# A change to a kernel

A Trainium2 kernel in raw Bass for eight cores. Each change is traced through the code before it is run; then its result is given, and at the end why.

## The inputs

From the reference program:

~~~python
D_MODEL = 2048
BATCH = 4
SEQ = 4096
DEPTH = 1
N_DIFF_HEADS = 6
HEAD_DIM = 128
V_HEAD_DIM = 2 * HEAD_DIM
ATTN_QK_WIDTH = N_DIFF_HEADS * 2 * HEAD_DIM
ATTN_V_WIDTH = N_DIFF_HEADS * V_HEAD_DIM
LAYER_INDEX = 1
LAMBDA_INIT = 0.8 - 0.6 * math.exp(-0.3 * (LAYER_INDEX - 1))
Q_BLOCK = 128
ROPE_THETA = 500000.0
ROT_DIM = HEAD_DIM // 4
N_FOURIER_GROUPS = 4
FOURIER_GROUP_DIM = 128
FOURIER_WIDTH = N_FOURIER_GROUPS * FOURIER_GROUP_DIM
Q_END = ATTN_QK_WIDTH
K_END = Q_END + ATTN_QK_WIDTH
V_END = K_END + ATTN_V_WIDTH
F_END = V_END + FOURIER_WIDTH
GA_END = F_END + D_MODEL
GF_END = GA_END + D_MODEL
IN_WIDTH = GF_END
D_FF = ((8 * D_MODEL // 3 + 255) // 256) * 256
RMS_EPS = 1e-5
kernel_name = "gated_diffattn_fnet_hybrid_block"
def setup_inputs(seed: int = 0) -> dict:
    key = jax.random.key(seed)
    ks = jax.random.split(key, 16)
    f32 = jnp.float32
    def dense(k, fan_in, fan_out):
        return jax.random.normal(k, (fan_in, fan_out), f32) * fan_in ** -0.5
    return {
        "x": jax.random.normal(ks[0], (BATCH, SEQ, D_MODEL), f32),
        "g_mix": 1.0 + 0.02 * jax.random.normal(ks[1], (D_MODEL,), f32),
        "w_in": dense(ks[2], D_MODEL, IN_WIDTH),
        "lambda_q1": 0.1 * jax.random.normal(ks[3], (HEAD_DIM,), f32),
        "lambda_k1": 0.1 * jax.random.normal(ks[4], (HEAD_DIM,), f32),
        "lambda_q2": 0.1 * jax.random.normal(ks[5], (HEAD_DIM,), f32),
        "lambda_k2": 0.1 * jax.random.normal(ks[6], (HEAD_DIM,), f32),
        "g_subln": 1.0 + 0.02 * jax.random.normal(ks[7], (V_HEAD_DIM,), f32),
        "w_attn_branch": dense(ks[8], ATTN_V_WIDTH, D_MODEL),
        "w_four_branch": dense(ks[9], FOURIER_WIDTH, D_MODEL),
        "w_out": dense(ks[10], D_MODEL, D_MODEL),
        "g_ffn": 1.0 + 0.02 * jax.random.normal(ks[11], (D_MODEL,), f32),
        "w_gate": dense(ks[12], D_MODEL, D_FF),
        "w_up": dense(ks[13], D_MODEL, D_FF),
        "w_down": dense(ks[14], D_FF, D_MODEL),
        "g_final": 1.0 + 0.02 * jax.random.normal(ks[15], (D_MODEL,), f32),
    }
~~~

## The kernel

This version passes the check below. Parts that the changes do not touch are left out, as marked.

~~~python
import contextlib
import math
import numpy as np
import ml_dtypes
import concourse.bass as bass
import concourse.mybir as mybir
from concourse.bass_utils import run_bass_kernel_spmd
F32 = mybir.dt.float32
BF16 = mybir.dt.bfloat16
AF = mybir.ActivationFunctionType
ALU = mybir.AluOpType
AX = mybir.AxisListType
D = 2048
S_FULL = 4096
T_OWN = 2048
NH = 6
# ... lines 17 to 22 left out
EPS = 1e-5
ROPE_THETA = 500000.0
K1 = 1024
BASE = 16512
# ... lines 27 to 34 left out
    def mark(self, *key):
        self.n += self.step
        self.counts[(self.name, key)] = self.n
        self.counts[(self.name, 'end')] = self.n
        return self.sem, self.step
    def when(self, *key):
        if self.final:
            return self.sem, self.counts[(self.name, key)]
        return self.sem, 1
    def end(self):
        if self.final:
            return self.sem, self.counts[(self.name, 'end')]
        return self.sem, 1
# ... lines 48 to 51 left out
    def wait_ge(self, sem, value):
        if self.met.get(sem.name, 0) < value:
            self.met[sem.name] = value
            self.eng.wait_ge(sem, value)
# ... lines 56 to 61 left out
    def take(self, name, shape, dt):
        size = (4 if dt == F32 else 2) * int(np.prod(shape[1:]))
        off = self.at
        self.at += (size + 31) // 32 * 32
        assert self.at <= self.hi, (name, self.at)
        return self.nc.alloc_sbuf_tensor_at(self.tag + name, shape, dt, offset=BASE + off)
FORM_STEPS = 41
def projection_plan():
    pair = [(2 * i, 2 * i + 1) for i in range(34)]
    qkv, gate, kv = pair[:18], pair[18:], pair[6:18]
# ... lines 72 to 89 left out
    for P, (lo, hi) in ((1, w1), (2, w2), (3, w3)):
        slots = [(i, s) for i in range(lo, hi) for s in range(4) if order[i][0] == 'u']
        for s in range(FORM_STEPS):
            at_slot.setdefault(slots[s * len(slots) // FORM_STEPS], []).append((P, s))
    uses = []
# ... lines 95 to 99 left out
    def bank(key):
# ... lines 101 to 103 left out
    for i, (kd, P, m) in enumerate(order):
# ... lines 105 to 114 left out
        else:
# ... lines 116 to 129 left out
            nxt = bool(nu) and order[nu[0]][2] != m
# ... lines 131 to 152 left out
HOP = {0: 0, 1: 1, 2: 1, 3: 0}
# ... lines 154 to 163 left out
def projection_stage(g):
    nc, sig, dsig, pb = g.nc, g.sig, g.dsig, g.pb
    entries, uses, loads, last_use = projection_plan()
# ... lines 167 to 200 left out
    copied = sig("copied")
# ... lines 202 to 204 left out
    def bank_free(use):
        key = uses[use]
        if key[0] == 'f':
            return evicted.when('f', *key[1:])
        _, i, b = key
        e = entries[i]
        if b == 1:
            return summed.when(i, 'x7')
        if b == 2:
            return summed.when(i, 'y6')
        if b == 3:
            return summed.when(i, 'r3') if e['rope'] else evicted.when(i, 'o3')
        return evicted.when(i, 'o4')
    def out_free(n):
        return stored[n % 4].when(n - 4)
    def dest(m, P):
        c0 = P * 1024
# ... lines 222 to 232 left out
    def pe(e, w):
        def form(steps):
            for P, s in steps:
# ... lines 236 to 241 left out
                for j in range(2):
                    ins = e.matmul(pb[6 + j][:], lhsT=onesb[:], rhs=sqb[s % 2][:, j * 512:(j + 1) * 512], start=s == 0, stop=s == 15, skip_group_check=True)
                ins.then_inc(*sq_sum.mark(P, s))
        def prod(u, n, b, first):
            P, i = u['P'], u['i']
            use = u['bank'][b]
# ... lines 248 to 260 left out
            for k in range(8):
                w.wait_ge(*formed.when(P, k, c))
                ins = e.matmul(pb[use % 6][:], lhsT=lhs(k), rhs=hop[HOP[P]][:, c, k, :], start=first and k == 0, stop=k == 7, skip_group_check=True)
            ins.then_inc(*product.mark(i, n))
        for u in entries:
            P, i = u['P'], u['i']
            form(u['pre'])
            if u['kind'] == 'f':
                for t in range(2):
                    for q in range(2):
                        sl = slice((t * 2 + q) * 128, (t * 2 + q + 1) * 128)
                        use = u['bank'][t][q]
                        if use >= 6:
                            w.wait_ge(*bank_free(use - 6))
                        for k in range(16):
# ... lines 276 to 279 left out
                            ins = e.matmul(pb[use % 6][:], lhsT=hop[HOP[P]][:, c, k % 8, sl], rhs=wview(wi % 6)[:, k % 4, :], start=k == 0, stop=k == 15)
# ... lines 281 to 297 left out
    def act(e, w):
        def form(steps):
            for P, s in steps:
                if s == 16:
# ... lines 302 to 304 left out
                    for j in range(2):
                        sl = slice(j * 512, (j + 1) * 512)
                        e.activation(out=acc[0][:, sl], in_=pb[6 + j][:], func=AF.Ln, scale=1.0 / D, bias=epb[:, 0:1]).then_inc(*r_act.mark('ln', P, j))
                    for j in range(2):
                        sl = slice(j * 512, (j + 1) * 512)
# ... lines 310 to 364 left out
    def dve(e, w):
# ... lines 366 to 419 left out
        def rope(src, P, j, dst, i, tag, tail):
            sl = slice(j * 512, (j + 1) * 512)
# ... lines 422 to 439 left out
        for u in entries:
# ... lines 441 to 451 left out
            nxt = u['next_w']
            w.wait_ge(*product.when(i, 4))
            w.wait_ge(*copied.when(i))
            e.tensor_tensor(out=X[:], in0=B[4][:], in1=X[:], op=ALU.add).then_inc(*summed.mark(i, 'x4'))
# ... lines 456 to 460 left out
            e.tensor_tensor(out=Y[:], in0=B[1][:], in1=X[:], op=ALU.add).then_inc(*summed.mark(i, 'y1'))
# ... lines 462 to 480 left out
            if u['rope'] or u['kind2'] == 'g':
                e.tensor_tensor(out=X[:], in0=B[1][:], in1=X[:], op=ALU.add).then_inc(*summed.mark(i, 'x7'))
# ... lines 483 to 485 left out
            else:
                if n1 >= 4:
                    w.wait_ge(*out_free(n1))
                e.tensor_tensor(out=O1[:, 0:512], in0=B[1][:], in1=X[:], op=ALU.add).then_inc(*summed.mark(i, 'x7'))
            w.wait_ge(*product.when(i, 6))
            w.wait_ge(*summed.when(i, 'y2'))
            e.tensor_tensor(out=Y[:], in0=B[2][:], in1=Y[:], op=ALU.add).then_inc(*summed.mark(i, 'y6'))
            form(u['slots'][3])
    def pool(e, w):
        issued = [0]
        def issue(k):
            for _ in range(k):
# ... lines 498 to 501 left out
                kind, q, _ = loads[n]
                if n >= 6:
                    k0, _, i0 = loads[n - 6]
# ... lines 505 to 511 left out
                else:
                    e.dma_start(out=wr[n % 6][:], in_=g.w_z[q]).then_inc(*w_in[n % 6].mark(n))
# ... lines 514 to 582 left out
                e.dma_start(out=dst, in_=src).then_inc(*stored[n % 4].mark(n))
    return pe, act, dve, pool, sp
def head_rows(i):
    r = [(2 * (i // 4), (i % 4) * 16, 0, 16), (2 * (i // 4), 64 + (i % 4) * 16, 16, 16)]
    a = i * 96
    got = 0
    while got < 96:
        z, o = (a + got) // 128, (a + got) % 128
        n = min(128 - o, 96 - got)
        r.append((2 * z + 1 if z < 3 else 6 + z - 3, o, 32 + got, n))
        got += n
    return r
# ... lines 595 to 690 stand in the diff
    c_set = sig("c_set")
    lam_exp = sig("lam_exp")
    scored = sig("scored")
    exped = sig("exped")
    ratio = sig("ratio")
    mixed = sig("mixed")
    valued = sig("valued")
    gated = sig("gated")
    gcopied = sig("gcopied")
    copied = sig("o_copied")
    sqd = sig("sqd")
# ... lines 702 to 709 stand in the diff
    PART = [(0, 1536), (1536, 3072), (3072, 4096)]
    scale = 1.0 / math.sqrt(128.0)
    gates_done = {}
    for i in range(N + 1):
        for s in range(24):
            for a in slots[i][s]:
                if a[0] == 'g' and a[2] == 15:
                    gates_done.setdefault((i, s), []).append(a[1])
    def bank_free(key):
# ... lines 719 to 726 stand in the diff
            w.wait_ge(*s.end())
        def score(T):
            n, t = T // 6, T % 6
            c, part = t // 3, t % 3
# ... lines 731 to 743 stand in the diff
                o, k = a[1], a[2]
# ... lines 745 to 792 stand in the diff
        e.activation(out=lam_s[:, 2:4], in_=lam_s[:, 0:2], func=AF.Exp, scale=1.0).then_inc(*lam_exp.mark())
        for T in range(T_ALL):
            n, t = T // 6, T % 6
            c, part = t // 3, t % 3
            lo, hi = PART[part]
# ... lines 798 to 847 stand in the diff
            if i > 0:
                w.wait_ge(*o_out.when(i - 1))
            for j in range(2):
# ... lines 851 to 857 stand in the diff
        e.tensor_tensor(out=lam_w[:, 1, :], in0=lam_in[:, 2, :], in1=lam_in[:, 3, :], op=ALU.mult).then_inc(*c_set.mark('m1'))
        w.wait_ge(*c_set.when('m1'))
        e.reduce_sum(out=lam_s[:, 0:1], in_=lam_w[:, 0, :], axis=AX.X).then_inc(*c_set.mark('l0'))
        e.reduce_sum(out=lam_s[:, 1:2], in_=lam_w[:, 1, :], axis=AX.X).then_inc(*c_set.mark('lsum'))
        w.wait_ge(*lam_exp.when())
        e.tensor_tensor(out=lam_s[:, 4:5], in0=lam_s[:, 3:4], in1=lam_s[:, 2:3], op=ALU.subtract).then_inc(*c_set.mark('ld'))
        w.wait_ge(*c_set.when('ld'))
        e.tensor_scalar(out=lam_s[:, 5:6], in0=lam_s[:, 4:5], scalar1=-LAMBDA_INIT, scalar2=None, op0=ALU.add).then_inc(*c_set.mark('lam'))
        w.wait_ge(*c_set.when('lam'))
        late = []
        for T in range(T_ALL):
            i, s = T // 24, T % 24
            if T % 6 == 0 and T > 0:
                mix(T // 6 - 1)
# ... lines 872 to 892 stand in the diff
    def pool(e, w):
# ... lines 894 to 902 stand in the diff
                if i > 0 and j == 0:
# ... lines 904 to 911 stand in the diff
                square(i - 2)
            for s in range(24):
                for o in gates_done.get((i, s), []):
                    if o % 2 == 1 and nxt < 32:
                        load_weight(nxt)
                        nxt += 1
        square(N - 1)
    def sp(e, w):
# ... lines 920 to 935 stand in the diff
                w.wait_ge(*scored.when(24 * (i - 1) - 1))
            for c in range(2):
                for (m, o, p0, n) in head_rows(2 * h + c):
                    e.dma_start(out=qh[i % 2][p0:p0 + n, c, :], in_=g.q_scr[m, o:o + n, qb * 512:(qb + 1) * 512]).then_inc(*q_in[i % 2].mark(i))
        def transpose(n):
            i, qt = n // 4, n % 4
            if i >= 2:
# ... lines 943 to 949 stand in the diff
            scr = g.ga_raw if m < 16 else g.gf_raw
            e.dma_start(out=scr[j, :, m % 16, :], in_=go[o % 2][:]).then_inc(*g_out[o % 2].mark(o))
        def store(i):
            h, qb = i // 4, i % 4
            w.wait_ge(*normed.when(i))
            e.dma_start(out=g.oT_scr[qb, :, 2 * h:2 * h + 2, :], in_=on[:]).then_inc(*o_out.mark(i))
        load_k(0)
        load_q(0)
# ... lines 958 to 966 stand in the diff
            h = i // 4
            if T % 6 == 0 and T > 0:
                transpose(T // 6 - 1)
# ... lines 970 to 985 stand in the diff
            for o in gates_done.get((N, s), []):
                store_gate(o)
        store(N - 1)
    return pe, act, dve, pool, sp
def fourier_stage(g):
    nc, sig, dsig, pb = g.nc, g.sig, g.dsig, g.pb
    s_ = Space(nc, "d_", 0, 212832)
    fsb = s_.take("f", [128, 16, 512], BF16)
    tab = [[s_.take(f"t{i}{v}", [128, 16, 512], BF16) for v in range(2)] for i in range(2)]
    cdb = s_.take("cd", [128, 4, 128], BF16)
    cdf = s_.take("cdf", [128, 4, 128], F32)
    X = [s_.take(f"x{i}", [128, 4, 512], BF16) for i in range(2)]
    a2 = [s_.take(f"a{i}", [128, 2, 512], F32) for i in range(2)]
    yst = [s_.take(f"y{i}", [128, 2, 512], BF16) for i in range(2)]
    pab = pb[0:6]
    py = pb[6:8]
    f_in = dsig("f_in")
    cd_in = dsig("cd_in")
# ... lines 1004 to 1007 left out
    half = sig("half")
# ... lines 1009 to 1013 left out
    def pe(e, w):
        for s in g.stage_c_done:
            w.wait_ge(*s.end())
        for u, (rb, q) in enumerate(units):
            for v in range(2):
                for hf in range(2):
                    n = u * 4 + v * 2 + hf
                    w.wait_ge(*f_in.end())
                    w.wait_ge(*t_in[rb][v].end())
                    if n >= 6:
                        w.wait_ge(*folded.when((n - 6) // 4, (n - 6) // 2 % 2))
                    for k in range(8):
                        kk = hf * 8 + k
                        ins = e.matmul(pab[n % 6][:], lhsT=fsb[:, kk, q * 128:(q + 1) * 128], rhs=tab[rb][v][:, kk, :], start=k == 0, stop=k == 7)
                    ins.then_inc(*pos.mark(u, v, hf))
            for im in range(2):
                w.wait_ge(*cd_cast.end())
# ... lines 1031 to 1035 left out
    def act(e, w):
        for s in g.stage_c_done:
            w.wait_ge(*s.end())
        for u, (rb, q) in enumerate(units):
            for v in range(2):
# ... lines 1041 to 1044 left out
                e.copy(out=a2[u % 2][:, v, :], in_=pab[n % 6][:]).then_inc(*half.mark(u, v))
# ... lines 1046 to 1050 left out
    def dve(e, w):
        for s in g.stage_c_done:
            w.wait_ge(*s.end())
        w.wait_ge(*cd_in.end())
        e.tensor_copy(out=cdb[:], in_=cdf[:]).then_inc(*cd_cast.mark())
        for u, (rb, q) in enumerate(units):
            for v in range(2):
                n = u * 4 + v * 2
                w.wait_ge(*pos.when(u, v, 0))
                w.wait_ge(*half.when(u, v))
# ... lines 1061 to 1066 left out
    def sp(e, w):
        for s in g.stage_c_done:
            w.wait_ge(*s.end())
        for c0 in range(0, 16, 8):
            e.dma_start(out=fsb[:, c0:c0 + 8, :], in_=g.f_scr[c0 * 128:(c0 + 8) * 128, :].rearrange("(c p) n -> p c n", p=128)).then_inc(*f_in.mark(c0))
# ... lines 1072 to 1083 left out
def channel_stage(g):
    nc, sig, dsig, pb = g.nc, g.sig, g.dsig, g.pb
# ... lines 1086 to 1114 left out
    aT = at("a", 64 * K1, [128, 44, 1024], BF16)
# ... lines 1116 to 1125 left out
    v_in = [dsig(f"e_v_in{i}") for i in range(2)]
# ... lines 1127 to 1141 left out
    copied = sig("e_copied")
# ... lines 1143 to 1146 left out
    uses = {}
    frees = []
    def plan_use(key, signal, event):
        uses[key] = len(frees)
# ... lines 1151 to 1173 left out
    def bank(key):
        return pb[uses[key] % 8]
    def bank_free(key):
        signal, event = frees[uses[key] - 8]
        return signal.when(*event)
# ... lines 1179 to 1204 left out
    def pe(e, w):
# ... lines 1206 to 1212 left out
        for dc in range(16):
            w.wait_ge(*w_ready(('af', dc)))
            W = wslot(('af', dc))
            for tb in range(4):
# ... lines 1217 to 1219 left out
                for k in range(12):
                    ins = e.matmul(bank(('a', dc, tb))[:], lhsT=W[:, k, :], rhs=on_all[:, tb, k, :], start=k == 0, stop=k == 11)
# ... lines 1222 to 1224 left out
                for k in range(4):
                    ins = e.matmul(bank(('f', dc, tb))[:], lhsT=W[:, 12 + k, :], rhs=y_all[:, tb, k, :], start=k == 0, stop=k == 3)
                ins.then_inc(*product.mark('f', dc, tb))
        for i, (p, dc, j) in enumerate(seq):
# ... lines 1229 to 1231 left out
            for k in range(16):
                w.wait_ge(*merged.when('m', k, tb))
                ins = e.matmul(bank(('o', i))[:], lhsT=wslot(('o', p, dc))[:, k, :], rhs=mT[:, tb, k, :], start=k == 0, stop=k == 15)
# ... lines 1235 to 1240 left out
        def prod(hf, ff, n, b, first):
# ... lines 1242 to 1254 left out
            for k in range(8):
                w.wait_ge(*formed.when(hf, k, c))
                ins = e.matmul(bank((hf, ff, b))[:], lhsT=lhs[:, k, :], rhs=h_ops[:, c, k, :], start=first and k == 0, stop=k == 7, skip_group_check=True)
            ins.then_inc(*product.mark(hf, ff, n))
        for hf in range(2):
# ... lines 1260 to 1270 left out
            for dc in range(16):
                for j in range(2):
                    w.wait_ge(*bank_free(('d', hf, dc, j)))
                    for ff in range(44):
                        key = ('d', hf, dc, ff // 16)
                        w.wait_ge(*w_ready(key))
                        w.wait_ge(*summed.when(hf, ff, 'a1'))
                        ins = e.matmul(bank(('d', hf, dc, j))[:], lhsT=wslot(key)[:, ff % 16, :], rhs=aT[:, ff, j * 512:(j + 1) * 512], start=ff == 0, stop=ff == 43)
# ... lines 1279 to 1340 left out
    def dve(e, w):
# ... lines 1342 to 1423 left out
        for hf in range(2):
            w.wait_ge(*formed.when(hf, 7, 5))
            combine(hf, 0, (1, 5, 2, 7, 6))
            for ff in range(44):
# ... lines 1428 to 1450 left out
                e.tensor_tensor(out=X[:], in0=B[1][:], in1=X[:], op=ALU.add).then_inc(*summed.mark(hf, ff, 'x7'))
                w.wait_ge(*product.when(hf, ff, 6))
                w.wait_ge(*summed.when(hf, ff, 'y2'))
                e.tensor_tensor(out=Y[:], in0=B[2][:], in1=Y[:], op=ALU.add).then_inc(*summed.mark(hf, ff, 'y6'))
                w.wait_ge(*silu.when(hf, ff, 'x'))
                e.tensor_tensor(out=aT[:, ff, 0:512], in0=X[:], in1=B[4][:], op=ALU.mult).then_inc(*summed.mark(hf, ff, 'a0'))
                w.wait_ge(*summed.when(hf, ff, 'y6'))
                e.tensor_tensor(out=aT[:, ff, 512:1024], in0=Z[:], in1=Y[:], op=ALU.mult).then_inc(*summed.mark(hf, ff, 'a1'))
                if hf == 1 and 2 <= ff < 34:
                    finish(ff - 2)
            for dc in range(16):
                for j in range(2):
                    w.wait_ge(*product.when('d', hf, dc, j))
                    w.wait_ge(*v_in[j].when(hf, dc))
                    dst = vb[j][:] if hf == 0 else x3T[:, dc, j * 512:(j + 1) * 512]
                    e.tensor_tensor(out=dst, in0=bank(('d', hf, dc, j))[:], in1=vb[j][:], op=ALU.add).then_inc(*down.mark(hf, dc, j))
# ... lines 1467 to 1469 left out
        for j in range(2):
            for dc in range(16):
# ... lines 1472 to 1474 left out
                e.scalar_tensor_tensor(out=x3, in0=x3, scalar=g_fin_s[:, dc:dc + 1], in1=Rb[:, 2 + j, :], op0=ALU.mult, op1=ALU.mult).then_inc(*final.mark(32 + j * 16 + dc))
    def pool(e, w):
        for s in g.stage_d_done:
            w.wait_ge(*s.end())
        for n, (src, kn, key) in enumerate(wq):
            if n >= 6:
                old = wq[n - 6][2]
                if old[0] == 'af':
                    w.wait_ge(*product.when('f', old[1], 3))
                elif old[0] == 'o':
                    w.wait_ge(*product.when('o', slot_i(old[1], old[2], 1)))
                elif old[0] == 'd':
                    w.wait_ge(*product.when('d', old[1], old[2], 1))
                else:
                    w.wait_ge(*combined.when(comb_no(old[1], old[2], 6)))
                    w.wait_ge(*product.when(old[1], old[2], 3 if old[0] == 'g' else 4))
            e.dma_start(out=wr[n % 6][:, 0:kn, :], in_=src).then_inc(*w_in[n % 6].mark(n))
    def sp(e, w):
        for s in g.stage_d_done:
            w.wait_ge(*s.end())
# ... lines 1495 to 1538 left out
        for hf in range(2):
# ... lines 1540 to 1550 left out
            for dc in range(16):
                for j in range(2):
# ... lines 1553 to 1562 left out
                    e.dma_start(out=vb[j][:], in_=g.x2_scr[dc, tb]).then_inc(*v_in[j].mark(hf, dc))
# ... lines 1564 to 1573 left out
        w.wait_ge(*fin_out[0].end())
        w.wait_ge(*fin_out[1].end())
        w.wait_ge(*last_out.end())
# ... lines 1577 to 1579 left out
def program(counts, final):
# ... lines 1581 to 1583 left out
    def din(name, shape, dt=F32):
        return nc.dram_tensor(name, shape, dt, kind="ExternalInput").ap()
    def dscr(name, shape, dt):
        return nc.dram_tensor(name, shape, dt, kind="Internal").ap()
    g.xT = din("xT", [16, 128, S_FULL])
    g.w_z = din("w_z", [68, 128, 16, 128])
    g.w_f = din("w_f", [4, 128, 4, 512])
    g.w_af = din("w_af", [16, 128, 16, 128])
    g.w_o = din("w_o", [16, 128, 16, 128])
    g.w_gu = din("w_gu", [44, 128, 32, 128])
    g.w_dn = din("w_dn", [16, 128, 44, 128])
    g.g_mix = din("g_mix", [128, 16])
    g.sgn = din("sgn", [128, 1])
    g.g_ffn = din("g_ffn", [128, 16])
    g.g_final = din("g_final", [128, 16])
    g.g_sub = din("g_sub", [128, 2])
    g.lams = din("lams", [4, 128])
    g.rope_c = din("rope_c", [128, S_FULL])
    g.rope_s = din("rope_s", [128, S_FULL])
# ... lines 1603 to 1608 stand in the diff
    g.vT_scr = dscr("vT_scr", [12, 128, S_FULL], BF16)
    g.f_scr = dscr("f_scr", [T_OWN, F_W], BF16)
    g.ga_scr = dscr("ga_scr", [2, 128, 16, 512], BF16)
    g.gf_scr = dscr("gf_scr", [2, 128, 16, 512], BF16)
    g.ga_raw = dscr("ga_raw", [2, 128, 16, 512], F32)
    g.gf_raw = dscr("gf_raw", [2, 128, 16, 512], F32)
    g.oT_scr = dscr("oT_scr", [4, 128, 12, 512], BF16)
    g.yT_scr = dscr("yT_scr", [4, 128, 4, 512], BF16)
    g.h1_scr = dscr("h1_scr", [128, 16, 2, 512], BF16)
    g.x2_scr = dscr("x2_scr", [16, 4, 128, 512], F32)
    g.x3_scr = dscr("x3_scr", [16, 2, 128, 512], F32)
    with contextlib.ExitStack() as st:
        g.ps = st.enter_context(nc.psum_tensor("ps", [128, 8, 512], F32))
        g.pb = [g.ps[:, i, :] for i in range(8)]
        g.sig = lambda name: Signal(st.enter_context(nc.semaphore("s_" + name)), name, 1, counts, final)
        g.dsig = lambda name: Signal(st.enter_context(nc.semaphore("d_" + name)), name, 16, counts, final)
# ... lines 1625 to 1627 left out
        def _(eng):
# ... lines 1629 to 1632 left out
        def _(eng):
# ... lines 1634 to 1637 left out
        def _(eng):
# ... lines 1639 to 1642 left out
        def _(eng):
# ... lines 1644 to 1647 left out
        def _(eng):
# ... lines 1649 to 1694 left out
def make_in_maps(x, g_mix, w_in, lambda_q1, lambda_k1, lambda_q2, lambda_k2, g_subln,
                 w_attn_branch, w_four_branch, w_out, g_ffn, w_gate, w_up, w_down, g_final):
    f = lambda a: np.ascontiguousarray(np.asarray(a, dtype=np.float32))
    def blk(w):
        w = f(w)
        kt, nt = w.shape[0] // 128, w.shape[1] // 128
        return np.ascontiguousarray(w.reshape(kt, 128, nt, 128).transpose(2, 1, 0, 3))
    x = f(x)
    tabs = [host_tables(0), host_tables(1)]
    common = {
        "w_z": blk(f(w_in)[:, z_columns()]),
        "w_f": np.ascontiguousarray(f(w_in)[:, 4608:5120].reshape(4, 4, 128, 512).transpose(0, 2, 1, 3)),
        "w_af": np.concatenate([blk(w_attn_branch), blk(w_four_branch)], 2),
        "w_o": blk(w_out), "w_gu": np.concatenate([blk(w_gate), blk(w_up)], 2), "w_dn": blk(w_down),
# ... lines 1709 to 1714 stand in the diff
    for c in range(8):
        b, half = c // 2, c % 2
        pos, sg, rope_c, rope_s, dft_c, dft_s, dft_cd = tabs[half]
        m = dict(common)
        m.update({"xT": np.ascontiguousarray(x[b][pos].T).reshape(16, 128, S_FULL), "rope_c": rope_c, "rope_s": rope_s, "dft_c": dft_c, "dft_s": dft_s,
                  "dft_cd": dft_cd, "sgn": np.full((128, 1), sg, np.float32)})
        in_maps.append(m)
    return in_maps
_NC_CACHE = {}
def kernel(**inputs):
    in_maps = make_in_maps(**inputs)
    if 'nc' not in _NC_CACHE:
        _NC_CACHE['nc'] = build_nc()
    nc = _NC_CACHE['nc']
    res = run_bass_kernel_spmd(nc, in_maps, core_ids=list(range(8)))
    outp = np.empty((4, S_FULL, D), np.float32)
    for c in range(8):
        b, half = c // 2, c % 2
        outp[b, 2 * own_order() + half] = res.results[c]["out"].reshape(D, T_OWN).T
    return outp
~~~

## The check

Each version is built for the chip and then run in the instruction-level simulator with its race detector on. The run must end, and the outputs must be finite and agree with the reference within bounds. A version can fail by a data race, a semaphore race, a deadlock, NaN or inf, wrong values, a read of memory that it has not written, or a refusal by the build. The simulator fills memory that was never written with NaN and refuses most reads of bytes that still belong to an earlier tile.

## Change 1, to the kernel above

~~~diff
--- before.py
+++ after.py
@@ -595,96 +595,65 @@
 def attention_plan():
     n_items = 24
     want = [6] + [2] * 23
-    for i in range(9):
-        want[1 + (i * 23) // 9] += 1
+    for x in range(8):
+        want[1 + (x * 23) // 8] += 1
     rest = 64 - sum(want)
     gate = 0
-    side = 0
+    slots = [[[] for _ in range(24)] for _ in range(n_items + 1)]
     uses = []
-    slots = [[[] for _ in range(24)] for _ in range(n_items + 1)]
-    gate_at = {}
-    gate_bank = {}
-    ss_bank = {}
-    val_bank = {}
-    def use(key):
-        uses.append(key)
-        return len(uses) - 1
     def spread(i, lo, hi, atoms):
         for x, atom in enumerate(atoms):
             slots[i][lo + x * (hi - lo) // len(atoms)].append(atom)
-    last = [None, None]
-    before = {}
-    def take(bank, key):
-        before[key] = last[bank]
-        last[bank] = key
     for i in range(n_items + 1):
-        outs = []
         count = want[i] if i < n_items else rest
-        for _ in range(count):
-            outs.append(gate)
-            gate += 1
-        atoms = []
-        for x, o in enumerate(outs):
-            bank = (side + (x + 1) // 2) % 2 if x < 3 and i > 0 else (side + x) % 2
-            gate_bank[o] = bank
-            half = [('g', o, k) for k in range(16)]
-            if x == 0 and i >= 2:
-                take(bank, ('g', o))
-                ss_bank[i - 2] = 1 - side
-                take(1 - side, ('s', i - 2))
-                atoms += half[:8] + [('s', i - 2)] + half[8:]
-            else:
-                take(bank, ('g', o))
-                atoms += half
-            gate_at[o] = (i, None)
-        if i == 0:
-            spread(i, 0, 24, atoms)
-            side = 0
-        else:
-            spread(i, 0, 10, atoms)
-            nb = (1 - side) if len(outs) == 3 else side
-            val_bank[i - 1] = (nb, 1 - nb)
-            take(nb, ('v', i - 1, 0))
-            take(1 - nb, ('v', i - 1, 1))
-            spread(i, 10, 24, [('v', i - 1, x // 32, x % 32) for x in range(64)])
-            side = nb
-    ss_bank[n_items - 1] = side
-    take(side, ('s', n_items - 1))
-    return slots, gate_bank, ss_bank, val_bank, before
+        lead = 24 if i == 0 else 9 if count == 2 else 10
+        outs = list(range(gate, gate + count))
+        gate += count
+        uses += [('g', o) for o in outs]
+        spread(i, 0, lead, [('g', o, k) for o in outs for k in range(16)])
+        if i > 0:
+            uses += [('v', i - 1, 0), ('v', i - 1, 1)]
+            spread(i, lead, 24, [('v', i - 1, x // 32, x % 32) for x in range(64)])
+    bank = {key: x % 2 for x, key in enumerate(uses)}
+    before = {key: uses[x - 2] if x >= 2 else None for x, key in enumerate(uses)}
+    return slots, bank, before
 def attention_stage(g):
     nc, sig, dsig, pb = g.nc, g.sig, g.dsig, g.pb
-    slots, gate_bank, ss_bank, val_bank, before = attention_plan()
+    slots, side, before = attention_plan()
     s_ = Space(nc, "c_", 0, 212832)
-    kT = [s_.take(f"k{i}", [128, S_FULL], BF16) for i in range(3)]
-    vh = s_.take("v", [128, 32, 256], BF16)
+    kT = [s_.take(f"k{i}", [128, S_FULL], BF16) for i in range(4)]
+    vh = [s_.take(f"v{j}", [128, 32, 128], BF16) for j in range(2)]
     qh = [s_.take(f"q{i}", [128, 2, 512], BF16) for i in range(2)]
     p1 = [s_.take(f"pa{i}", [128, S_FULL], BF16) for i in range(3)]
     p2 = s_.take("pb", [128, S_FULL], BF16)
     aT = [s_.take(f"at{i}", [128, 32, 512], BF16) for i in range(2)]
     h1 = s_.take("h1", [128, 16, 2, 512], BF16)
-    gw = [s_.take(f"gw{i}", [128, 16, 128], BF16) for i in range(4)]
+    gw = [s_.take(f"gw{i}", [128, 16, 128], BF16) for i in range(2)]
     go = [s_.take(f"go{i}", [128, 512], F32) for i in range(2)]
     oo = s_.take("oo", [128, 2, 512], F32)
     sq = s_.take("sq", [128, 2, 512], BF16)
     rstd = s_.take("rstd", [128, 512], F32)
     on = s_.take("on", [128, 2, 512], BF16)
     ones = s_.take("ones", [128, 128], BF16)
+    dg = [s_.take(f"dg{i}", [128, 4, 128], BF16) for i in range(3)]
+    eye = s_.take("eye", [128, 128], F32)
     sums = [s_.take(f"sm{i}", [128, 2, 4], F32) for i in range(2)]
     small = [s_.take(f"ss{i}", [128, 8], F32) for i in range(2)]
-    lam_in = nc.alloc_sbuf_tensor_at("c_lam", [128, 4, 128], F32, offset=BASE + 60 * K1)
-    lam_w = nc.alloc_sbuf_tensor_at("c_lamw", [128, 2, 128], F32, offset=BASE + 62 * K1)
+    lam_in = nc.alloc_sbuf_tensor_at("c_lam", [128, 4, 128], F32, offset=BASE + 70 * K1)
+    lam_w = nc.alloc_sbuf_tensor_at("c_lamw", [128, 2, 128], F32, offset=BASE + 72 * K1)
     lam_s = s_.take("lams", [128, 8], F32)
     gsb = s_.take("gs", [128, 2], F32)
     gss = s_.take("gss", [128, 2], F32)
-    epsb = s_.take("eps", [128, 1], F32)
     score_bank = [g.ps[:, 0:3, :].rearrange("p a b -> p (a b)"), g.ps[:, 3:6, :].rearrange("p a b -> p (a b)")]
     wb = [pb[6], pb[7]]
-    k_in = [dsig(f"k_in{i}") for i in range(3)]
-    v_in = dsig("v_in")
+    ssb = pb[2]
+    SS_SLOT = 8
+    k_in = [dsig(f"k_in{i}") for i in range(4)]
+    v_in = [dsig(f"v_in{j}") for j in range(2)]
     q_in = [dsig(f"q_in{i}") for i in range(2)]
-    tr = [dsig(f"tr{i}") for i in range(3)]
+    tr = [[dsig(f"tr{i}{x}") for x in range(2)] for i in range(3)]
     h1_in = dsig("h1_in")
-    gw_in = [dsig(f"gw_in{i}") for i in range(4)]
+    gw_in = [dsig(f"gw_in{i}") for i in range(2)]
     g_out = [dsig(f"g_out{i}") for i in range(2)]
     o_out = dsig("o_out")
     c_in = dsig("c_in")
@@ -702,8 +671,9 @@
     ss_mm = sig("ss_mm")
     inv = sig("inv")
     normed = sig("normed")
+    diag = sig("diag")
     g.stage_c_done = [c_set, lam_exp, scored, exped, ratio, mixed, valued, gated, gcopied, copied, sqd, ss_mm, inv,
-                      normed, v_in, h1_in, o_out, c_in] + k_in + q_in + tr + gw_in + g_out
+                      normed, diag, h1_in, o_out, c_in] + k_in + q_in + v_in + tr[0] + tr[1] + tr[2] + gw_in + g_out
     N = 24
     G = 4 * N
     T_ALL = 6 * G
@@ -719,8 +689,6 @@
         old = before[key]
         if old[0] == 'g':
             return gcopied.when(old[1])
-        if old[0] == 's':
-            return inv.when('ln', old[1])
         return copied.when(old[1], old[2])
     def pe(e, w):
         for s in g.stage_a_done:
@@ -731,13 +699,15 @@
             i, qt = n // 4, n % 4
             mm = 2 * (i // 4) + c
             if part == 0:
-                w.wait_ge(*k_in[mm % 3].when(mm))
+                w.wait_ge(*k_in[mm % 4].when(mm))
                 w.wait_ge(*q_in[i % 2].when(i))
             if T >= 2:
                 w.wait_ge(*exped.when(T - 2))
+            if T >= 48 and T % 24 == SS_SLOT + 2:
+                w.wait_ge(*inv.when('ln', T // 24 - 2))
             lo, hi = PART[part]
             for x in range(lo, hi, 512):
-                ins = e.matmul(score_bank[T % 2][:, x - lo:x - lo + 512], lhsT=qh[i % 2][:, c, qt * 128:(qt + 1) * 128], rhs=kT[mm % 3][:, x:x + 512], start=True, stop=True)
+                ins = e.matmul(score_bank[T % 2][:, x - lo:x - lo + 512], lhsT=qh[i % 2][:, c, qt * 128:(qt + 1) * 128], rhs=kT[mm % 4][:, x:x + 512], start=True, stop=True)
             ins.then_inc(*scored.mark(T))
         def atom(a):
             if a[0] == 'g':
@@ -745,48 +715,55 @@
                 m, j = o // 2, o % 2
                 if k == 0:
                     w.wait_ge(*h1_in.end())
-                    w.wait_ge(*gw_in[m % 4].when(m))
+                    w.wait_ge(*gw_in[m % 2].when(m))
                     if before[('g', o)] is not None:
                         w.wait_ge(*bank_free(('g', o)))
-                ins = e.matmul(wb[gate_bank[o]][:], lhsT=gw[m % 4][:, k, :], rhs=h1[:, k, j, :], start=k == 0, stop=k == 15, skip_group_check=True)
+                ins = e.matmul(wb[side[('g', o)]][:], lhsT=gw[m % 2][:, k, :], rhs=h1[:, k, j, :], start=k == 0, stop=k == 15, skip_group_check=True)
                 if k == 15:
                     ins.then_inc(*gated.mark(o))
-            elif a[0] == 'v':
+            else:
                 i, j, kt = a[1], a[2], a[3]
                 if kt == 0:
-                    w.wait_ge(*v_in.when(i // 4))
+                    w.wait_ge(*v_in[j].when(i // 4))
+                    w.wait_ge(*bank_free(('v', i, j)))
+                if j == 0 and kt % 16 == 0:
                     for qt in range(4):
-                        w.wait_ge(*tr[(4 * i + qt) % 3].when(4 * i + qt))
-                    w.wait_ge(*bank_free(('v', i, j)))
-                ins = e.matmul(wb[val_bank[i][j]][:], lhsT=vh[:, kt, j * 128:(j + 1) * 128], rhs=aT[i % 2][:, kt, :], start=kt == 0, stop=kt == 31, skip_group_check=True)
+                        w.wait_ge(*tr[(4 * i + qt) % 3][kt // 16].when(4 * i + qt))
+                ins = e.matmul(wb[side[('v', i, j)]][:], lhsT=vh[j][:, kt, :], rhs=aT[i % 2][:, kt, :], start=kt == 0, stop=kt == 31, skip_group_check=True)
                 if kt == 31:
                     ins.then_inc(*valued.mark(i, j))
-            else:
-                i = a[1]
-                bank = wb[ss_bank[i]]
-                w.wait_ge(*sqd.when(i))
-                w.wait_ge(*bank_free(('s', i)))
-                e.matmul(bank[:], lhsT=ones[:], rhs=sq[:, 0, :], start=True, stop=False, skip_group_check=True)
-                e.matmul(bank[:], lhsT=ones[:], rhs=sq[:, 1, :], start=False, stop=True, skip_group_check=True).then_inc(*ss_mm.mark(i))
+        def sum_squares(i):
+            w.wait_ge(*sqd.when(i))
+            w.wait_ge(*diag.when(4 * i + 3))
+            e.matmul(ssb[:], lhsT=ones[:], rhs=sq[:, 0, :], start=True, stop=False, skip_group_check=True)
+            e.matmul(ssb[:], lhsT=ones[:], rhs=sq[:, 1, :], start=False, stop=False, skip_group_check=True)
+            e.matmul(ssb[:], lhsT=ones[:], rhs=dg[i % 3][:].rearrange("p a b -> p (a b)"), start=False, stop=True, skip_group_check=True).then_inc(*ss_mm.mark(i))
         w.wait_ge(*c_set.when('ones'))
         score(0)
         for T in range(T_ALL):
             if T + 1 < T_ALL:
                 score(T + 1)
+            if T + 1 >= 48 and (T + 1) % 24 == SS_SLOT:
+                sum_squares((T + 1) // 24 - 2)
             for a in slots[T // 24][T % 24]:
                 atom(a)
+        w.wait_ge(*exped.end())
         for s in range(24):
+            if s == SS_SLOT:
+                sum_squares(N - 2)
             for a in slots[N][s]:
                 atom(a)
-        atom(('s', N - 1))
+        w.wait_ge(*inv.when('ln', N - 2))
+        sum_squares(N - 1)
     def act(e, w):
         for s in g.stage_a_done:
             w.wait_ge(*s.end())
-        def invert(i):
+        def log_of_sum(i):
             w.wait_ge(*ss_mm.when(i))
             if i > 0:
                 w.wait_ge(*normed.when(i - 1))
-            e.activation(out=rstd[:], in_=wb[ss_bank[i]][:], func=AF.Ln, scale=1.0 / 256.0, bias=epsb[:, 0:1]).then_inc(*inv.mark('ln', i))
+            e.activation(out=rstd[:], in_=ssb[:], func=AF.Ln, scale=1.0 / 256.0).then_inc(*inv.mark('ln', i))
+        def rstd_of_log(i):
             w.wait_ge(*inv.when('ln', i))
             e.activation(out=rstd[:], in_=rstd[:], func=AF.Exp, scale=-0.5).then_inc(*inv.mark('exp', i))
         w.wait_ge(*c_set.when('lsum'))
@@ -798,50 +775,56 @@
             w.wait_ge(*scored.when(T))
             if c == 0 and part == 0:
                 if n >= 3:
-                    w.wait_ge(*tr[n % 3].when(n - 3))
+                    for x in range(2):
+                        w.wait_ge(*tr[n % 3][x].when(n - 3))
                 if n >= 2:
-                    w.wait_ge(*ratio.when('c', n - 2))
+                    w.wait_ge(*diag.when(n - 2))
             if c == 1 and part < 2 and n >= 1:
                 w.wait_ge(*mixed.when(n - 1, part))
             if c == 1 and part == 0 and n == 0:
                 w.wait_ge(*c_set.when('lam'))
             dst = p1[n % 3] if c == 0 else p2
             e.activation(out=dst[:, lo:hi], in_=score_bank[T % 2][:, 0:hi - lo], func=AF.Exp, scale=scale, accum_out=sums[n % 2][:, c, part:part + 1]).then_inc(*exped.mark(T))
-            if T // 24 >= 2 and T % 24 == 3:
-                invert(T // 24 - 2)
-        invert(N - 2)
-        invert(N - 1)
+            if T >= 48 and T % 24 == SS_SLOT:
+                log_of_sum(T // 24 - 2)
+            if T >= 48 and T % 24 == SS_SLOT + 1:
+                rstd_of_log(T // 24 - 2)
+        for i in range(N - 2, N):
+            log_of_sum(i)
+            rstd_of_log(i)
     def dve(e, w):
         for s in g.stage_a_done:
             w.wait_ge(*s.end())
         def mix(n):
             sm, sl = sums[n % 2], small[n % 2]
+            i, qt = n // 4, n % 4
             w.wait_ge(*exped.when(6 * n + 5))
             if n >= 2:
-                w.wait_ge(*mixed.when(n - 2, 1))
+                w.wait_ge(*diag.when(n - 2))
             e.reduce_sum(out=sl[:, 0:2], in_=sm[:, :, 0:3], axis=AX.X).then_inc(*ratio.mark('s', n))
             w.wait_ge(*ratio.when('s', n))
-            e.reciprocal(out=sl[:, 2:4], in_=sl[:, 0:2]).then_inc(*ratio.mark('i', n))
+            e.reciprocal(out=sl[:, 2:3], in_=sl[:, 1:2]).then_inc(*ratio.mark('i', n))
             w.wait_ge(*ratio.when('i', n))
-            e.tensor_scalar(out=sl[:, 4:5], in0=sl[:, 3:4], scalar1=lam_s[:, 5:6], scalar2=None, op0=ALU.mult).then_inc(*ratio.mark('c', n))
+            e.tensor_scalar(out=sl[:, 4:5], in0=sl[:, 0:1], scalar1=sl[:, 2:3], scalar2=lam_s[:, 5:6], op0=ALU.mult, op1=ALU.mult).then_inc(*ratio.mark('c', n))
             w.wait_ge(*ratio.when('c', n))
             for x in range(2):
                 sl_ = slice(x * 2048, (x + 1) * 2048)
-                e.tensor_scalar(out=p2[:, sl_], in0=p2[:, sl_], scalar1=sl[:, 4:5], scalar2=None, op0=ALU.mult).then_inc(*ratio.mark('p', n, x))
-            for x in range(2):
-                sl_ = slice(x * 2048, (x + 1) * 2048)
-                w.wait_ge(*ratio.when('p', n, x))
-                e.scalar_tensor_tensor(out=p1[n % 3][:, sl_], in0=p1[n % 3][:, sl_], scalar=sl[:, 2:3], in1=p2[:, sl_], op0=ALU.mult, op1=ALU.add).then_inc(*mixed.mark(n, x))
+                e.scalar_tensor_tensor(out=p1[n % 3][:, sl_], in0=p2[:, sl_], scalar=sl[:, 4:5], in1=p1[n % 3][:, sl_], op0=ALU.mult, op1=ALU.add).then_inc(*mixed.mark(n, x))
+                if x == 0 and qt == 3 and i >= 1:
+                    copy_out(i - 1, 1)
+            if i >= 3:
+                w.wait_ge(*ss_mm.when(i - 3))
+            e.tensor_scalar(out=dg[i % 3][:, qt, :], in0=eye[:], scalar1=sl[:, 0:1], scalar2=sl[:, 0:1], op0=ALU.mult, op1=ALU.mult).then_inc(*diag.mark(n))
         def copy_gate(o):
             w.wait_ge(*gated.when(o))
             if o >= 2:
                 w.wait_ge(*g_out[o % 2].when(o - 2))
-            e.tensor_copy(out=go[o % 2][:], in_=wb[gate_bank[o]][:]).then_inc(*gcopied.mark(o))
+            e.tensor_copy(out=go[o % 2][:], in_=wb[side[('g', o)]][:]).then_inc(*gcopied.mark(o))
         def copy_out(i, j):
             w.wait_ge(*valued.when(i, j))
             if i > 0:
                 w.wait_ge(*normed.when(i - 1))
-            e.tensor_copy(out=oo[:, j, :], in_=wb[val_bank[i][j]][:]).then_inc(*copied.mark(i, j))
+            e.tensor_copy(out=oo[:, j, :], in_=wb[side[('v', i, j)]][:]).then_inc(*copied.mark(i, j))
         def normalise(i):
             w.wait_ge(*inv.when('exp', i))
             w.wait_ge(*copied.when(i, 1))
@@ -851,7 +834,6 @@
                 ins = e.scalar_tensor_tensor(out=on[:, j, :], in0=oo[:, j, :], scalar=gss[:, j:j + 1], in1=rstd[:], op0=ALU.mult, op1=ALU.mult)
             ins.then_inc(*normed.mark(i))
         e.memset(ones[:], 1.0).then_inc(*c_set.mark('ones'))
-        e.memset(epsb[:], EPS).then_inc(*c_set.mark('eps'))
         w.wait_ge(*c_in.end())
         e.tensor_scalar(out=gss[:], in0=gsb[:], scalar1=1.0 - LAMBDA_INIT, scalar2=None, op0=ALU.mult).then_inc(*c_set.mark('gss'))
         e.tensor_tensor(out=lam_w[:, 0, :], in0=lam_in[:, 0, :], in1=lam_in[:, 1, :], op=ALU.mult).then_inc(*c_set.mark('m0'))
@@ -872,21 +854,18 @@
             for o in late:
                 copy_gate(o)
             late = gates_done.get((i, s), [])
-            if i >= 1 and s == 18:
+            if i >= 1 and s == 17:
                 copy_out(i - 1, 0)
-            if i >= 2 and s == 0:
-                copy_out(i - 2, 1)
-            if i >= 2 and s == 5:
+            if i >= 2 and s == 11:
                 normalise(i - 2)
         mix(G - 1)
-        copy_out(N - 2, 1)
         for s in range(24):
             for o in late:
                 copy_gate(o)
             late = gates_done.get((N, s), [])
-            if s == 4:
+            if s == 11:
                 normalise(N - 2)
-            if s == 18:
+            if s == 17:
                 copy_out(N - 1, 0)
         copy_out(N - 1, 1)
         normalise(N - 1)
@@ -894,9 +873,9 @@
         for s in g.stage_a_done:
             w.wait_ge(*s.end())
         def load_weight(m):
-            if m >= 4:
-                w.wait_ge(*gated.when(2 * (m - 4) + 1))
-            e.dma_start(out=gw[m % 4][:], in_=g.w_z[36 + m]).then_inc(*gw_in[m % 4].mark(m))
+            if m >= 2:
+                w.wait_ge(*gated.when(2 * (m - 2) + 1))
+            e.dma_start(out=gw[m % 2][:], in_=g.w_z[36 + m]).then_inc(*gw_in[m % 2].mark(m))
         def square(i):
             for j in range(2):
                 w.wait_ge(*copied.when(i, j))
@@ -904,8 +883,8 @@
                     w.wait_ge(*ss_mm.when(i - 1))
                 ins = e.tensor_tensor(out=sq[:, j, :], in0=oo[:, j, :], in1=oo[:, j, :], op=ALU.mult)
             ins.then_inc(*sqd.mark(i))
-        nxt = 4
-        for m in range(4):
+        nxt = 2
+        for m in range(2):
             load_weight(m)
         for i in range(N + 1):
             if i >= 2:
@@ -920,16 +899,16 @@
         for s in g.stage_a_done:
             w.wait_ge(*s.end())
         def load_k(mm):
-            if mm >= 3:
-                o = mm - 3
+            if mm >= 4:
+                o = mm - 4
                 w.wait_ge(*scored.when(6 * (16 * (o // 2) + 15) + 3 * (o % 2) + 2))
             for (m, o, p0, n) in head_rows(mm):
-                e.dma_start(out=kT[mm % 3][p0:p0 + n, :], in_=g.k_scr[m, o:o + n, :]).then_inc(*k_in[mm % 3].mark(mm))
-        def load_v(h):
+                e.dma_start(out=kT[mm % 4][p0:p0 + n, :], in_=g.k_scr[m, o:o + n, :]).then_inc(*k_in[mm % 4].mark(mm))
+        def load_v(h, j):
             if h > 0:
-                w.wait_ge(*valued.when(4 * h - 1, 1))
+                w.wait_ge(*valued.when(4 * h - 1, j))
             for c0 in range(0, 32, 8):
-                e.dma_start_transpose(out=vh[:, c0:c0 + 8, :], in_=g.vT_scr[2 * h:2 * h + 2, :, c0 * 128:(c0 + 8) * 128].rearrange("a p n -> (a p) n")).then_inc(*v_in.mark(h))
+                e.dma_start_transpose(out=vh[j][:, c0:c0 + 8, :], in_=g.vT_scr[2 * h + j, :, c0 * 128:(c0 + 8) * 128]).then_inc(*v_in[j].mark(h))
         def load_q(i):
             h, qb = i // 4, i % 4
             if i >= 2:
@@ -943,7 +922,7 @@
                 w.wait_ge(*valued.when(i - 2, 1))
             for x in range(2):
                 w.wait_ge(*mixed.when(n, x))
-                e.dma_start_transpose(out=aT[i % 2][:, x * 16:(x + 1) * 16, qt * 128:(qt + 1) * 128], in_=p1[n % 3][:, x * 2048:(x + 1) * 2048]).then_inc(*tr[n % 3].mark(n))
+                e.dma_start_transpose(out=aT[i % 2][:, x * 16:(x + 1) * 16, qt * 128:(qt + 1) * 128], in_=p1[n % 3][:, x * 2048:(x + 1) * 2048]).then_inc(*tr[n % 3][x].mark(n))
         def store_gate(o):
             m, j = o // 2, o % 2
             w.wait_ge(*gcopied.when(o))
@@ -958,9 +937,11 @@
         load_k(1)
         e.dma_start(out=lam_in[:].rearrange("p a b -> p (a b)"), in_=bass.AP(g.lams.tensor, 0, [[0, 128], [1, 512]])).then_inc(*c_in.mark(0))
         e.dma_start(out=gsb[:], in_=g.g_sub).then_inc(*c_in.mark(1))
+        e.dma_start(out=eye[:], in_=g.eye).then_inc(*c_in.mark(2))
         for k0 in range(0, 16, 4):
             e.dma_start(out=h1[:, k0:k0 + 4, :, :], in_=g.h1_scr[:, k0:k0 + 4, :, :]).then_inc(*h1_in.mark(k0))
-        load_v(0)
+        load_v(0, 0)
+        load_v(0, 1)
         load_q(1)
         for T in range(T_ALL):
             i, s = T // 24, T % 24
@@ -970,16 +951,18 @@
                 n = T // 6
                 if n % 16 == 1 and h < NH - 1:
                     load_k(2 * h + 2)
-                if n % 16 == 15 and h < NH - 1:
+                if n % 16 == 5 and h < NH - 1:
                     load_k(2 * h + 3)
                 if n % 4 == 1 and i >= 1 and i + 1 < N:
                     load_q(i + 1)
+            if i >= 4 and i % 4 == 0 and s == 18:
+                load_v(h, 0)
+            if i >= 4 and i % 4 == 1 and s == 0:
+                load_v(h, 1)
             for o in gates_done.get((i, s - 2), []) if s >= 2 else gates_done.get((i - 1, s + 22), []):
                 store_gate(o)
-            if i >= 2 and s == 6:
+            if i >= 2 and s == 13:
                 store(i - 2)
-            if i >= 4 and i % 4 == 1 and s == 0:
-                load_v(h)
         transpose(G - 1)
         store(N - 2)
         for s in range(24):
@@ -1603,6 +1586,7 @@
     g.dft_c = din("dft_c", [T_OWN, 1024], BF16)
     g.dft_s = din("dft_s", [T_OWN, 1024], BF16)
     g.dft_cd = din("dft_cd", [128, 4, 128])
+    g.eye = din("eye", [128, 128])
     g.out = nc.dram_tensor("out", [16, 128, T_OWN], F32, kind="ExternalOutput").ap()
     g.q_scr = dscr("q_scr", [12, 128, T_OWN], BF16)
     g.k_scr = dscr("k_scr", [12, 128, S_FULL], BF16)
@@ -1709,6 +1693,7 @@
         "g_mix": np.ascontiguousarray(f(g_mix).reshape(16, 128).T),
         "g_ffn": np.ascontiguousarray(f(g_ffn).reshape(16, 128).T), "g_final": np.ascontiguousarray(f(g_final).reshape(16, 128).T),
         "g_sub": np.ascontiguousarray(f(g_subln).reshape(2, 128).T),
+        "eye": np.ascontiguousarray(np.eye(128, dtype=np.float32) * np.float32(256.0 * EPS)),
         "lams": np.ascontiguousarray(np.stack([f(lambda_q1), f(lambda_k1), f(lambda_q2), f(lambda_k2)], 0)),
     }
     in_maps = []
~~~

### Trace

**Step 1. Hunks in order.**
- `attention_plan`: eight extra gates instead of nine; lead 24, 9 or 10; work banks alternate; `side` and `before` come from one `uses` list.
- Buffers: `kT` 4, `vh` split in two, `gw` 2, new `dg` and `eye`, `epsb` gone, `lam_in`/`lam_w` moved; `ssb = pb[2]`.
- Semaphores: `k_in` 4, `v_in` 2, `tr` 3x2, `gw_in` 2, new `diag`.
- PE: `score` gains an `inv` wait; `sum_squares` replaces the 's' atoms.
- ACT: `invert` splits into Ln at slot 8 and Exp at slot 9, without a bias.
- DVE: unnormalised `mix`, diagonal write, `copy_out(i-1, 1)` inside `mix`, `normalise` at slot 11, also in the tail.
- Pool: two weight buffers.
- SP: K and V load places, `eye` load, `store(i-2)` at slot 13.
- Host: `eye` = 256·EPS·I.

**Step 2. Space.** The limit is near, so in bytes: kT 32768, vh 16384, qh 4096, p1 24576, p2 8192, aT 65536, h1 32768, gw 8192, go 4096, oo 4096, sq, rstd and on 6144, ones 256, dg 3072, eye 512, sums and small 128, lams, gs and gss 96. The sum is 210912, under 212832. `lam_in` at 71680 and `lam_w` at 73728..74752 lie in p1[2] (69632..77824). That buffer is first written at T=12, and ACT waits `c_set.when('lam')` at T=3. Closed.

**Step 3. Does `ssb` collide with scores?** `pb[2]` is the third bank of score_bank[0]. T%24==8 is even and part 2, 1024 columns, so it fills banks 0 and 1 only. The previous user of bank 2 is T-2 (part 0), and `score(T)` waits `exped.when(T - 2)`. The next even score, slot 10, is part 1 with 1536 columns and reaches bank 2; it waits `inv.when('ln', T // 24 - 2)`. The read and the writes are ordered. In the tail, `exped.end()` guards item 22 and the `inv` wait guards item 23.

**Step 4. Is the new mathematics the same?** p1 becomes e1 + e2·(s1/s2)(-λ), which is s1 times the old value. The column sums of `dg` add 256·EPS·s1², so Ln sees s1²(mean + EPS), and normalising cancels s1. Columns qt*128+q match aT. The group opens with start=True in its own bank and the two later matmuls accumulate. Operands are SBUF bf16 with fp32 pointer scalars. Legal and equivalent.

**Step 5. Buffer reuse in `mix`.** `sl` and `sums` are protected by `diag.when(n - 2)`. The coefficient `sl[:,4:5]` was last read by mixed(n-2), which is also behind exped(6n+5) through ACT's wait on mixed(n-1). `dg[i % 3]` is rewritten after `ss_mm.when(i - 3)`. Part 0 of p2 (0..1536) lies inside the half released by mixed(n,0). `eye` arrives under `c_in.end()`, which DVE waits before `mix`. p1 is overwritten only after both `tr[n%3][x]`. PE waits each half at kt 0 and 16 of j=0, and j=1 follows on the same queue. Nothing open here.

**Step 6. K, V and weights.** load_k(2) and load_k(3) fill free buffers; load_k(4) at n=17 waits head 0's last score of c=0, long issued. load_v(h,0) at slot 18 waits valued(4h-1,0), whose last atom x=31 falls at 9+31*15//64 = 16. load_v(h,1) waits valued(4h-1,1), issued at slot 23 of the item before. Weight m waits gated(2m-3), and Pool calls it when that same o completes. These agree.

**Step 7. Steady-state order, middle item i=10.** copied(8,1) comes in mix(39) at T=240, after valued(8,1), which PE issues at T=239. Pool's square(8) follows, PE's `sum_squares(8)` runs after score(248), ACT takes Ln at 248 and Exp at 249, DVE normalises at slot 11, SP stores at 13, and DVE's `copy_out(9, 0)` at 17 finds normed(8). Item 10 has two gates, which end at slots 4 and 8; DVE copies them at 5 and 9, SP stores at 6 and 10. No cycle in the body.

**Step 8. The tail: how many gates, and when?** `want` is 6 + 23*2 + 8 = 60, so `rest` is 4 where it was 3. Item 24 carries gates 60..63 as 64 atoms over slots 0..9. Atom k=15 lands at 150//64 = 2 for gate 60, 310//64 = 4 for 61, 470//64 = 7 for 62 and 630//64 = 9 for 63.

DVE's tail copies a gate one slot after it ends: 60 at s=3, 61 at s=5, 62 at s=8, 63 at s=10. Only then comes `if s == 11: normalise(N - 2)`.

**Step 9. Does copy_gate(62) depend on something behind normalise(22)?** `copy_gate` has `if o >= 2: w.wait_ge(*g_out[o % 2].when(o - 2))`, so copy_gate(62) at s=8 waits for the store of gate 60.

SP's main loop stops at i=23 and looks up `gates_done` only for items up to 23, so gate 60 is not stored there. The SP tail reads `transpose(G - 1)`, `store(N - 2)`, then `for s in range(24):` with `store_gate(o)`. So store_gate(60) stands after store(22).

`store(22)` begins with `w.wait_ge(*normed.when(i))`. In the main loop `normalise(i - 2)` reaches item 21 only; normed(22) is marked by the tail's `normalise(N - 2)` at s=11.

The circle: DVE at copy_gate(62) waits g_out(60); SP holds that store behind store(22); store(22) waits normed(22); DVE marks normed(22) only after copy_gate(62).

**Step 10. Can another path release it?** The wait on g_out[0] needs the increment of gate 60's own DMA, the only one that brings the count to that value, and SP alone issues it. The engines run their streams in program order, and the Trainium skill says VectorE's queue is strict FIFO. In the old tail, three gates 61..63 ended at 3, 6 and 9; the first copy that needed a tail store was 63 at s=10, and `normalise` stood at s=4, ahead of it. Moving it to 11 and adding a fourth gate removes that order.

**Step 11. Weighing.** The body traces clean for data order, space and values. The tail cycle between DVE and SP depends on no timing and is met on every schedule, after the last attention item and before stage C ends. The forecast is a run that stops with DVE at copy_gate(62) and SP at store(22).

Verdict before the run: it deadlocks (chance of passing: 3 in 100).

### Result

The version deadlocked.

~~~text
DeadlockException: Deadlock detected!
simulate(): machine quiescent with 5 timeline(s) still parked — deadlock:
  Core 0: DVE waits for SP, SP waits for DVE.
  Core 0: DVE is stuck at I-30364 (EventSemaphore, just before kernel.py:822): d_g_out0 (Sem146) is 480 and must be >= 496. SP I-37361 (DMACopy, kernel.py:930) would add 16, but comes 3 instructions after I-37358, where SP is stuck; 1 more instruction would add to it.
  Core 0: SP is stuck at I-37358 (EventSemaphore, just before kernel.py:934): s_normed (Sem163) is 22 and must be >= 23. DVE I-30373 (TensorScalarPtr, kernel.py:834) would add 1, but comes 9 instructions after I-30364, where DVE is stuck; 1 more instruction would add to it.
  Core 0: PE is stuck at I-10963 (EventSemaphore, just after kernel.py:721): s_gcopied (Sem158) is 62 and must be >= 63. DVE I-30365 (TensorCopy, kernel.py:822) would add 1, but comes 1 instruction after I-30364, where DVE is stuck; 1 more instruction would add to it.
  Core 0: PL is stuck at I-35119 (EventSemaphore, just before kernel.py:884): s_o_copied (Sem159) is 46 and must be >= 47. DVE I-30376 (TensorCopy, kernel.py:827) would add 1, but comes 12 instructions after I-30364, where DVE is stuck; 1 more instruction would add to it.
  Core 0: ACT is stuck at I-25269 (EventSemaphore, just before kernel.py:765): s_ss_mm (Sem161) is 23 and must be >= 24. PE I-11042 (Matmult, kernel.py:740) would add 1, but comes 79 instructions after I-10963, where PE is stuck.
~~~

## Trying a fix

Step 9 found this circle. `d_g_out0` at 480 of 496 lacks gate 60's store, the 31st on that semaphore; `s_normed` at 22 of 23 lacks `normalise(N - 2)`, which DVE reaches only after `copy_gate(62)`. PE, PL and ACT wait further down the same chain.

~~~diff
--- before.py
+++ after.py
@@ -965,8 +965,8 @@
                 store(i - 2)
         transpose(G - 1)
-        store(N - 2)
         for s in range(24):
             for o in gates_done.get((N, s), []):
                 store_gate(o)
+        store(N - 2)
         store(N - 1)
     return pe, act, dve, pool, sp
~~~

SP now stores gates 60 to 63 on `gcopied` alone, and DVE copies all four by s=10, before `normalise(N - 2)` at s=11. `store(N - 2)` still precedes `store(N - 1)`, so `o_out` and `on` keep their order. Counts per semaphore and buffer space are unchanged. The remaining risk is a race or wrong values that the stop hid, in the diagonal epsilon or in the later stages; the traced body makes that small. Chance of passing: 90 in 100.

The patched version passed the check.

The pass confirms that the circle of step 9 is gone and that no other fault stops the check; the patched version was not run on a chip. The patch cures the fault. It keeps the whole change and drops no overlap that the slots allow, since gate 63 is copied at s=10, before `normalise(N - 2)`. By the slots, `normalise(N - 2)` at s=5 to 7 of DVE's tail would also serve; that was not run.

## Why change 1 failed

The rule comes from the code: each engine runs its own stream in order and waits there, so a store that waits for a later step of DVE may not stand ahead of a store that DVE needs first. The skill's strict FIFO for VectorE agrees. Before the change the same SP order stood, but `normalise` at s=4 came before any copy that needed a tail store. A chip would hang too (not run), because the circle depends on no timing.

The trace in hindsight. The forecast was right, by the true cause. Steps 8 and 9 decided it, and both hold.

Step 10 overstates one point: "Moving it to 11 and adding a fourth gate removes that order". The move alone does it. With three gates, 63 is still copied at s=10, before 11, and needs gate 61's tail store. With four gates and `normalise` at s=4 that order would hold, though the new PE tail would close another circle: `normalise` would wait for `sum_squares(N - 2)` at PE's slot 8, behind gate 63's start at slot 7, which waits for the copy of gate 61 at s=5.

Step 4 calls the operands bf16 although the diagonal write reads the fp32 `eye`; nothing turned on it. The pass of the patched version supports the closings of steps 2 to 7 in the simulator only. The trace named no second fault.

To carry over. When a change moves a step to a later slot in one engine's hand-written epilogue, replay the epilogues of every engine that exchanges semaphores with it. Check that no store queued ahead of the loop waits for the moved step while that step's engine, before it reaches that step, waits for a store queued later.
